# A change to a kernel

A Trainium2 kernel in raw Bass. Each change is traced through the code before it is run; then its result is given, and at the end why.

## The inputs

From the reference program:

~~~python
D_MODEL = 1024
BATCH = 1
SEQ = 512
DEPTH = 2
H_A = 8
D_A = 64
H_I = 4
D_I = 64
TOPK_MAX = 256
H_B = 4
D_B = 64
D_FF = 2816
CONV_W = 3
PLE_DIM = 256
ROPE_THETA = 10000.0
Q_BLOCK = 128
EPS = 1e-6
W_A = H_A * D_A
W_B = H_B * 2 * D_B
N_IN = W_A + D_A + D_A + H_I * D_I + D_I + H_I + 2 * (H_B * 2 * D_B) + W_B + 2 * D_MODEL
DEPTH_2 = 1
CHUNK = 64
N_PREV_CHUNKS = 8
BAND = (N_PREV_CHUNKS + 1) * CHUNK
HEAD_DIM = 64
N_HEADS_ATTN = 8
N_HEADS_RWKV = 8
D_ATTN = N_HEADS_ATTN * HEAD_DIM
D_RWKV = N_HEADS_RWKV * HEAD_DIM
REL_CLIP = 128
DECAY_LORA = 64
AAA_LORA = 64
MV_LORA = 32
GATE_LORA = 160
N_GROUPS = 4
EXPERTS_PER_GROUP = 8
N_EXPERTS = N_GROUPS * EXPERTS_PER_GROUP
TOP_K_IN_GROUP = 2
D_EXPERT = 256
D_PLE = 256
DEEPNORM_ALPHA = (2 * DEPTH_2) ** 0.25
DEEPNORM_BETA = (8 * DEPTH_2) ** -0.25
LN_EPS = 1e-5
GN_EPS = 64e-5
NEG_INF = -1e30
Q0 = 0
K0 = D_ATTN
V0 = 2 * D_ATTN
RW0 = 3 * D_ATTN
RW_COLS = 3 * D_RWKV + DECAY_LORA + AAA_LORA + GATE_LORA
def setup_inputs(seed=0):
    out = dict(first_inputs(seed))
    for name, value in second_inputs(seed + 1).items():
        if name != "x":
            out[name + "_2"] = value
    return out
def setup_inputs(seed=0):
    import zlib
    import numpy as np
    out = dict(_drawn_inputs(seed))
    spreads = {}
    factors = {'g_qa': 5.098,
     'g_ka': 5.593,
     'lam_q1': 2.971,
     'lam_k2': 2.721,
     'g_ple_norm': 3.547,
     'rel_bias_2': 44.139,
     'decay_up_2': 6.228,
     'aaa_base_2': 8.0,
     'k_k_2': 200.0,
     'k_a_2': 8.0,
     'r_k_2': 3.493,
     'gn_g_2': 30.923,
     'gn_b_2': 78.153,
     'router_grp_bias_2': 6.672,
     'router_exp_bias_2': 22.042}
    for name, (base, spread) in spreads.items():
        noise = np.random.default_rng([zlib.crc32(name.encode()), seed]).standard_normal(out[name].shape)
        drawn = base * np.exp(spread * noise) if base else spread * noise
        out[name] = __import__('jax').numpy.asarray(drawn.astype(out[name].dtype))
    for name, factor in factors.items():
        out[name] = (out[name] * factor).astype(out[name].dtype)
    return out
~~~

## The kernel

This version passes the check below. Parts that the changes do not touch are left out, as marked.

~~~python
import math
from contextlib import ExitStack
import numpy as np
import concourse.bass as bass
from concourse import mybir
F32 = mybir.dt.float32
F32R = mybir.dt.float32r
I32 = mybir.dt.int32
ALU = mybir.AluOpType
ACT = mybir.ActivationFunctionType
AX = mybir.AxisListType
E = mybir.EngineType
T = 512
D = 1024
# ... lines 15 to 20 left out
ALPHA = 2.0 ** 0.25
# ... lines 22 to 28 left out
PER_LAYER = 66
SECOND = 2 * PER_LAYER
HEADS = ["ki", "qi0", "qi1", "ka", "qb0", "qb1", "qb2", "qb3", "kb0", "kb1", "kb2", "kb3", "qa0", "qa1", "qa2", "qa3"]
def const_table():
    parts = {}
    out = []
    at = 0
# ... lines 36 to 58 left out
    put("tri", np.concatenate([s < t, s <= t], axis=1))
    put("lv1", (s // 2 == t // 2) & (s % 2 == 1) & (t % 2 == 0))
# ... lines 61 to 74 left out
    at = 0
# ... lines 76 to 86 left out
class Signal:
# ... lines 88 to 92 left out
    def inc(self, ins, event):
        assert self.order[self.sent] == event, (event, self.order[self.sent])
        self.sent += 1
        ins.then_inc(self.sem, self.step)
class Own:
    def __init__(self, sem):
        self.sem, self.n = sem, 0
    def inc(self, ins):
        self.n += 1
        ins.then_inc(self.sem, 1)
    def __call__(self):
        return self.sem, self.n
class Banks:
# ... lines 106 to 108 left out
        self.opened = [0] * len(aps)
        self.at = {}
    def plan(self, key, b):
        assert key not in self.at, key
        self.uses[b] += 1
        self.at[key] = (b, self.uses[b])
    def ap(self, key):
        return self.aps[self.at[key][0]]
# ... lines 117 to 119 left out
        self.opened[b] = n
# ... lines 121 to 123 left out
        self.opened[b] = max(self.opened[b], 1)
        return n == 1
    def full(self, key):
        b, n = self.at[key]
        return self.full_of[b], n
    def filled(self, ins, key):
        ins.then_inc(self.full_of[self.at[key][0]], 1)
# ... lines 131 to 133 left out
    def emptied(self, ins, key):
        ins.then_inc(self.free_of[self.at[key][0]], 1)
def program(nc, A, out, sizes, cparts, stop=None):
# ... lines 137 to 139 left out
    with ExitStack() as ctx:
# ... lines 141 to 148 left out
        at = here()
# ... lines 150 to 153 left out
        at = here()
# ... lines 155 to 157 left out
        at = here()
# ... lines 159 to 162 left out
        at = here()
# ... lines 164 to 167 left out
        at = here()
# ... lines 169 to 176 left out
        def C(name):
            a, b = cparts[name]
            return cst[:, a:b]
        def K(name, j=None):
            a, b = sp[name]
            return sml[:, a:b] if j is None else sml[:, a + j:a + j + 1]
        def A_(off, n):
            return ar[:, off:off + n]
        def A3(off, k, n=T):
            return ar[:, off:off + k * n].rearrange("p (k n) -> p k n", n=n)
        def R3(off, k, n=T):
            return arr[:, off:off + k * n].rearrange("p (k n) -> p k n", n=n)
        def tz(a, n=1):
            return tiny[:, a:a + n]
        def S_(i):
            return scr[:, i, :]
        def tt(ti):
            return slice(128 * ti, 128 * ti + 128)
        def bc(ap, shape):
            return ap.to_broadcast(shape)
        def part(t, n, n_cols):
            return t[:, n % 3, 0:sizes[n]].rearrange("p (k n) -> p k n", n=n_cols)
        blk2 = C("blk").rearrange("p (h d) -> p h d", h=2)[:, :, 0]
        ident, ones = C("ident"), C("ones")
        weight = tz(0, 8)
        SQ, ACC, U = [S_(0), S_(1)], S_(2), [S_(3), S_(4), S_(5)]
        def normcols(r):
            return tz(8 + 4 * (r % 2), 4)
# ... lines 205 to 211 stand in the diff
            bank.plan(("sum", r), 6)
            if r >= 6:
                bank.plan(("mean", r), 7)
                bank.plan(("var", r), 6)
                bank.plan(("var4", r), 6)
            bank.plan(("spread", r), 7)
        def plan_linear(name, n0, n_tiles, ring=4, at=[0]):
            for i in range(n_tiles):
                bank.plan((name, i), at[0] % ring)
                at[0] += 1
                block_end[n0 + i // 2] = (name, i)
        def plan_win(li):
            n0 = PER_LAYER * li
            at = 0
            for s in range(21):
                if s == 4:
                    for ti in range(4):
                        bank.plan(("wv", li, ti), at % 4)
                        at += 1
                    block_end[n0 + 2] = ("wv", li, 3)
                if s < 16:
                    bank.plan(("win", li, s), at % 4)
                    at += 1
                    block_end[n0 + (s // 2 if s < 4 else s // 2 + 1)] = ("win", li, s)
                elif s < 20:
# ... lines 237 to 247 left out
                if t is not None:
# ... lines 249 to 277 left out
        def cuts_at(m, s):
            if m == 2:
                half = [(8, 8), (20, 9), (32, 10)]
                half = [(p, SECOND + n) for p, n in half]
            else:
                half = [(16 * b + 8, PER_LAYER * m + 13 + b) for b in range(8)]
            return [n for p, n in half if pieces_by(m, s - 1) < p <= pieces_by(m, s)]
# ... lines 285 to 374 left out
        def plan_recurrence():
            ring = 0
            for stage in range(5):
                j = stage
                if j < 4:
# ... lines 380 to 383 left out
                    for name in PREP_BANKS:
# ... lines 385 to 510 left out
        pv = Signal(sem("pv"), [(x, j) for j in range(4) for x in
                                ("kkT", "lw", "cc", "tm", "t2", "kT", "s2", "krec", "aT", "PC", "R", "A", "BK", "e3p", "aT2",
                                 "kT3", "X", "XT1", "XT", "L2", "L4", "L8", "L16", "L32")])
# ... lines 514 to 553 left out
        HQ, RU, RL = [S_(6), S_(7), S_(8)], [S_(9), S_(10)], [S_(11), S_(12)]
# ... lines 555 to 586 left out
        WDX, GDX = S_(5), [S_(6), S_(8)]
        omu = tz(152, 15)
        hm = (C("blk")[:, 0:1], C("blk")[:, 64:65])
        LORA, SCAN_MASK, KSQ, S2, E1, E3 = [S_(0), S_(1)], S_(2), S_(3), S_(4), S_(5), S_(6)
        GU, GSQ, GS2, YB = S_(7), S_(8), [S_(9), S_(10), S_(11)], [S_(12 + i) for i in range(4)]
        XA, XB = (R3(5632, 4), R3(7680, 4)), (R3(9728, 4), R3(11776, 4))
        def c8(ap):
            return ap.rearrange("p (c t) -> p c t", c=8)
        def cells(ap, n):
            return [ap[:, 512 * i:512 * i + 512] for i in range(n)]
        class Place:
            def __init__(self, j):
                ca = cparts["cos"][0]
                flat = hT[:, :, :].rearrange("p k n -> p (k n)")
                if j % 2 == 0:
                    AR, two, three, self.BV, room, self.st = (A_(5632, 1024), A_(6656, 1024), A_(7680, 1536), A_(9216, 512),
                                                              A_(9728, 4096), A_(13824, 256))
                else:
                    AR, two, three, self.BV, room, self.st = (A_(0, 1024), A_(1024, 1024), cst[:, ca:ca + 1536],
                                                              A_(14080, 512), flat, A_(14592, 256))
                self.AR, self.AR4 = AR, AR.rearrange("p (c w t) -> p c w t", c=8, w=2)
                self.Bt, self.Kt = cells(two, 2)
                self.Bn, self.Kn, self.Vn = cells(three, 3)
                self.LR, self.MK = room[:, 0:1024], room[:, 1024:2048]
                self.LT = self.LR.rearrange("p (g w n) -> p g w n", g=8, w=2)[:, :, 0, :]
                self.X, self.XT, self.T1, self.Lm = cells(room[:, 2048:4096], 4)
# ... lines 613 to 619 stand in the diff
        places = [Place(j) for j in range(4)]
        def p_of(m):
            return (PP2, PH2, PL2) if m == 2 else (pp, ph, pl)
        def csq_at(r, k):
            return S_(7 + k)
        def qk_of(m, s, e):
            kind, ti, h = jobs[m][s]
            n = wide(ti)
            if kind == "b":
                r0 = 64 * e
                return (A_(QB + 512 * h, 512)[r0:r0 + 64, tt(ti)], A_(KB + 512 * h, 512)[r0:r0 + 64, 0:n],
                        C("causal")[:, 512 - n:512])
            r0 = 64 * (h % 2)
            if kind == "a":
                mask = C("causal")[:, 384:512] if ti == 0 else mb[:, ti, 0:n]
                return A_(QA + 512 * (h // 2), 512)[r0:r0 + 64, tt(ti)], A_(KA, 512)[r0:r0 + 64, 0:n], mask
            return (A_(QO + 512 * (h // 2), 512)[r0:r0 + 64, tt(ti)], A_(KO + 512 * (h // 2), 512)[r0:r0 + 64, 0:n],
                    bias[:, h, 512 - n:512])
        def p1_of(s):
            return P1[s % 4]
        def flat(ap):
            return ap.rearrange("p a b -> p (a b)")
        XE = [flat(scr[0:SLOT, 2 * i:2 * i + 2, :]) for i in range(3)]
        ACTED = [S_(6)[0:SLOT, 0:256], S_(6)[0:SLOT, 256:512]]
        LOWER, HIDDEN = S_(15)[0:SLOT, :], S_(16)[0:SLOT, :]
# ... lines 645 to 649 left out
        hf, hr = flat(hT[:, :, :]), flat(hTr[:, :, :])
        PARTS = ([(hf[:, 0:2048], hr[:, 0:2048])] + [(A_(2048 * i, 2048), arr[:, 2048 * i:2048 * i + 2048]) for i in range(4)] +
                 [(cst[:, a_:a_ + 2048], cstr[:, a_:a_ + 2048]), (hf[:, 2048:4096], hr[:, 2048:4096])])
# ... lines 653 to 655 left out
        class Experts:
            def __init__(self):
# ... lines 658 to 666 left out
                self.half = Signal(sem("e_half"), range(NT))
# ... lines 668 to 678 left out
            def used(self, i, part):
                b = self.bank(i)
                return self.half(i) if part == 0 else b.full(("hid", i)) if part == 1 else b.full(("dn", i, 1))
# ... lines 682 to 690 left out
        def R(a, n, x=None):
            return RO[:, a:a + n] if x is None else RO[:, a:a + n].rearrange("p (x y) -> p x y", x=x)
# ... lines 693 to 695 left out
        before, count_to = cm[:, 0:128], cm[:, 128:192]
# ... lines 697 to 712 left out
        def tensor_engine(pe):
            def opened(key, b=bank):
                if not b.first(key):
                    pe.wait_ge(*b.before(key))
                return b.ap(key)
# ... lines 718 to 752 left out
            def column_sums(key, src, cols, ready):
# ... lines 754 to 756 left out
                for ti in range(4):
                    mm = pe.matmul(ps[:, n * ti:n * ti + n], src[:, tt(ti)], cols, start=True, stop=True)
# ... lines 759 to 773 left out
            def norm_sums(r):
# ... lines 775 to 777 left out
                for src, when in ((ACC, added((r, 6))), (last, ready)):
                    pe.wait_ge(*when)
                    for ti in range(4):
                        mm = pe.matmul(ps[:, ti:ti + 1], src[:, tt(ti)], ones[:, 0:1], start=src is ACC and ti == 0,
                                       stop=src is not ACC, skip_group_check=True)
# ... lines 783 to 811 left out
            def first_projections(li):
# ... lines 813 to 823 left out
                for s in range(21):
# ... lines 825 to 869 left out
                    if t is not None:
# ... lines 871 to 873 left out
                    if t is not None:
# ... lines 875 to 884 left out
            def rotate(li, t):
                ps = opened(("rot", li, t))
                pe.wait_ge(*(bank.empty(("win", li, t))))
                mm = pe.matmul(ps, C("rot"), head_at(t), start=True, stop=True)
# ... lines 889 to 984 left out
            def branches(m, n0, xa, xb, ready):
                for j in range(4):
                    split(n0 + j)
                    w = weights(n0 + j, 256)
                    for i in range(2):
                        c = slice(128 * i, 128 * i + 128)
                        for which, src in ((0, xa), (1, xb)):
# ... lines 992 to 994 left out
                            tile(("branch", m, 2 * j + i, which), w, c,
                                 [(4 * which + k, src[0][:, k, :], src[1][:, k, :]) for k in range(4)])
# ... lines 997 to 1120 left out
        def vector_engine(dve):
# ... lines 1122 to 1148 left out
            def rms(r, gain):
# ... lines 1150 to 1152 left out
                for k in range(KT + 1):
                    if k < KT:
                        if k >= 3:
                            dve.wait_ge(*x((r, k - 3)))
                        ins = dve.scalar_tensor_tensor(out=U[k % 3], in0=hT[:, k, :], scalar=K(gain, k), in1=bank.ap(key),
                                                       op0=ALU.mult, op1=ALU.mult)
                        if k < KT - 1:
                            u_done.inc(ins, (r, k))
                        else:
                            bank.emptied(ins, key)
# ... lines 1163 to 1166 left out
            def layer_norm(r, gname, bname, j, split=True):
# ... lines 1168 to 1172 left out
                for k in range(KT):
                    ins = dve.tensor_tensor(hT[:, k, :], hT[:, k, :], bank.ap(key), ALU.add)
                    if k == KT - 1:
                        bank.emptied(ins, key)
                    else:
                        ctr.inc(ins, (r, k))
# ... lines 1179 to 1197 left out
            def first_projections(li):
# ... lines 1199 to 1205 left out
                for s in range(21):
# ... lines 1207 to 1235 left out
                    if gi is not None:
# ... lines 1237 to 1241 left out
                        src = bank.ap(key)[:, 0:32].rearrange("p (t h) -> p t h", t=4)[:, :, 0:n]
                        query = gi % 2
                        bank.emptied(dve.tensor_scalar(cols, src, 1.0 if query else 1.0 / 64, 64 * EPS if query else EPS,
# ... lines 1245 to 1247 left out
                    if gi is not None:
# ... lines 1249 to 1256 left out
                    if t is not None:
# ... lines 1258 to 1262 left out
            def score(li, i):
# ... lines 1264 to 1268 left out
                if h == 0:
                    dve.wait_ge(*bank.empty(("wv", li, ti)))
                    ins = dve.tensor_scalar(m, RL[i % 2][:, 0:n], w_, None, ALU.mult)
                else:
                    dve.wait_ge(*scored((li, i - 1)))
                    ins = dve.scalar_tensor_tensor(out=m, in0=RL[i % 2][:, 0:n], scalar=w_, in1=m, op0=ALU.mult, op1=ALU.add)
                scored.inc(ins, (li, i))
            def choose(li):
                for ti in (1, 2, 3):
# ... lines 1278 to 1281 left out
                    v.inc(dve.tensor_tensor(m, m, C("causal")[:, 512 - n:512], ALU.add))
# ... lines 1283 to 1292 left out
                    v.inc(dve.tensor_tensor(m, m, C("causal")[:, 512 - n:512], ALU.add))
                    yield
            def rope(li, t):
                dst = head_at(t)
# ... lines 1297 to 1299 left out
                bank.emptied(dve.tensor_tensor(u, bank.ap(key), C("sin"), ALU.mult), key)
                dve.wait_ge(*bank.empty(key))
                dve.wait_ge(*cosd((li, t)))
                if not is_key(t):
                    turned.inc(dve.tensor_tensor(dst, dst, u, ALU.add), (li, t))
                    return
                v.inc(dve.tensor_tensor(dst, dst, u, ALU.add))
# ... lines 1307 to 1309 left out
                bank.emptied(dve.tensor_tensor(dst, dst, bank.ap(key), ALU.mult), key)
# ... lines 1311 to 1315 left out
            def attention(m, pick):
                todo = jobs[m]
                for s in range(len(todo) + 6):
                    for n in cuts_at(m, s):
                        cuts_to(n)
                    if s < len(todo):
                        kind, ti, h = todo[s]
                        for e in range(2 if kind == "b" else 1):
# ... lines 1324 to 1326 left out
                            dst = P2[s % 2] if e else p1_of(s)
# ... lines 1328 to 1337 left out
                            bank.emptied(dve.tensor_tensor_reduce(dst[:, 0:n], bank.ap(key)[:, 0:n], mask, scale_of(m, s, e),
# ... lines 1339 to 1418 left out
            def out_linear(name, n0, r, alpha):
                for k in range(8):
# ... lines 1421 to 1424 left out
                    if alpha:
                        ins = dve.scalar_tensor_tensor(out=hT[:, k, :], in0=hT[:, k, :], scalar=ALPHA, in1=bank.ap(key),
                                                       op0=ALU.mult, op1=ALU.add)
                    else:
                        ins = dve.tensor_tensor(hT[:, k, :], bank.ap(key), hT[:, k, :], ALU.add)
                    bank.emptied(ins, key)
# ... lines 1431 to 1477 left out
            def ple(m, n0, r):
                for k in range(8):
# ... lines 1480 to 1487 left out
                    if m < 2:
                        ins = dve.tensor_tensor(hT[:, k, :], hT[:, k, :], s, ALU.add)
                    else:
                        ins = dve.scalar_tensor_tensor(out=hT[:, k, :], in0=hT[:, k, :], scalar=ALPHA, in1=s,
                                                       op0=ALU.mult, op1=ALU.add)
                    ple_h.inc(ins, (m, k))
# ... lines 1494 to 1521 left out
            dve.tensor_tensor(bias[:, :, 448:512], bias[:, :, 448:512], bc(C("chunk").unsqueeze(1), [128, 8, 64]),
# ... lines 1523 to 1540 left out
            def tail():
                def center(r, ti, src, dst):
                    if r == 8:
                        ins = dve.tensor_scalar(lcol(r, ti, 2), lcol(r, ti, 0), -1.0 / D, None, ALU.mult)
                    else:
                        ins = dve.tensor_scalar(lcol(r, ti, 2), lcol(r, ti, 0), lcol(r, ti, 1), -1.0 / D, ALU.add, ALU.mult)
                    meaned.inc(ins, (r, ti))
# ... lines 1548 to 1550 left out
                    v.inc(dve.scalar_tensor_tensor(out=dst, in0=src, scalar=lcol(r, ti, 2), in1=LN_G[r],
                                                   op0=ALU.add, op1=ALU.mult))
                def finish(r, ti, src, dst):
                    col = lcol(r, ti, 4)
                    dve.wait_ge(*spreadsq((r, ti)))
                    varied.inc(dve.tensor_scalar(col, lcol(r, ti, 3), 1.0 / D, LN_EPS, ALU.mult, ALU.add), (r, ti))
                    dve.wait_ge(*rooted((r, ti)))
                    v.inc(dve.reciprocal(col, col))
                    dve.wait_ge(*v())
                    normed.inc(dve.scalar_tensor_tensor(out=dst, in0=src, scalar=col, in1=LN_B[r], op0=ALU.mult, op1=ALU.add),
# ... lines 1561 to 1616 left out
        def scalar_engine(act):
# ... lines 1618 to 1635 left out
            def high(event, k, src, ready):
                act.wait_ge(*ready)
                xh.inc(act.activation(XH[:, k, :], src, ACT.Copy), event)
# ... lines 1639 to 1644 left out
            def rms(r, between=None):
                root(("sum", r), normcols(r), nroot, r)
                for k in range(KT):
                    high((r, k), k, U[k % 3], u_ready(r, k))
                    if between is not None and k == 0:
# ... lines 1650 to 1662 left out
            def first_projections(li):
# ... lines 1664 to 1671 left out
                for s in range(21):
# ... lines 1673 to 1694 left out
                    if gi is not None:
# ... lines 1696 to 1705 left out
            def attention(m):
                todo = jobs[m]
                for s in range(len(todo) + 6):
                    for n in cuts_at(m, s):
                        cuts_to(n)
                    if s < len(todo):
                        kind, ti, h = todo[s]
                        n = wide(ti)
                        for e in range(2 if kind == "b" else 1):
                            dst = P2[s % 2] if e else p1_of(s)
                            c, c_sum, _ = unit(m, s, e)
                            act.wait_ge(*bank.empty(("qk", m, s, e)))
                            sexp.inc(act.activation(dst[:, 0:n], dst[:, 0:n], ACT.Exp, scale=-1.0, bias=c, accum_out=c_sum),
# ... lines 1719 to 1728 left out
                    if 0 <= s - 3 < len(todo) and todo[s - 3][2] == (3 if todo[s - 3][0] == "b" else 7):
# ... lines 1730 to 1732 left out
                        src = bank.ap(key).rearrange("p (h n) -> p h n", h=4)
# ... lines 1734 to 1738 left out
                        elif kind == "a":
                            oa_hi.inc(act.activation(oah[:, :, tt(ti)], src, ACT.Copy), (m, ti))
                        else:
                            bank.emptied(act.activation(ya[:, :, tt(ti)], src, ACT.Copy), key)
# ... lines 1743 to 1908 left out
        def pool_engine(pool):
            pool.wait_ge(c_in, 16)
            for li in layers:
                for t in range(16):
                    pool.wait_ge(*bank.full(("rot", li, t)))
                    cosd.inc(pool.tensor_tensor(head_at(t), head_at(t), C("cos"), ALU.mult), (li, t))
# ... lines 1915 to 1981 left out
        def tensor_recurrence(pe, opened, split, weights, xs, spread_heads, beside):
# ... lines 1983 to 1997 left out
            def small(key, lhs, rhs):
                ps = opened(key)
                for c in range(8):
                    for h in range(2):
                        pr = 64 * (c % 2)
                        col = 64 * (2 * (c // 2) + h)
                        mm = pe.matmul(ps[pr:pr + 64, col:col + 64], lhs[pr:pr + 64, col:col + 64],
                                       rhs[pr:pr + 64, col:col + 64], start=True, stop=True)
                bank.filled(mm, key)
            def prep(j):
                p = places[j]
                lora = LORA[j % 2]
                pe.wait_ge(lora_in[j % 2], 16 * (j // 2 + 1))
                pe.wait_ge(*pa("wd"))
                for name, r0 in (("lowd", 0), ("lowa", 64)):
                    ps = opened((name, j))
                    mm = pe.matmul(ps, lora[r0:r0 + 64, 0:128], WD[r0:r0 + 64, :], start=True, stop=True)
                    bank.filled(mm, (name, j))
                yield
                ps = opened(("kksum", j))
                pe.wait_ge(*pa(("ksq", j)))
                for ti in range(4):
                    mm = pe.matmul(ps[:, 2 * ti:2 * ti + 2], KSQ[:, tt(ti)], blk2, start=True, stop=True)
                bank.filled(mm, ("kksum", j))
                yield
                spread_heads(("kkspread", j), p.kcols.rearrange("p (t h) -> p t h", t=4), pv(("krec", j)))
                ps = opened(("bonus", j))
                mm = pe.matmul(ps, C("blk"), S2, start=True, stop=True)
# ... lines 2026 to 2040 stand in the diff
                    pe.wait_ge(*pv((ready, j)))
                    for i in range(4):
# ... lines 2043 to 2058 stand in the diff
                    pe.wait_ge(*pv((f"L{m}", j)))
                    if m > 2:
                        pe.wait_ge(*bank.empty((f"i{m // 2}c", j)))
                    small((f"i{m}a", j), p.Lm, p.X)
                    yield
                    pe.wait_ge(*bank.empty((f"i{m}a", j)))
                    if m < 32:
                        small((f"i{m}b", j), p.XT, p.T1)
                    small((f"i{m}c", j), p.T1, p.XT)
                    yield
            def scan(j):
                p = places[j]
                y = bank.ap(("y", j))
                for c in range(8):
                    pr = 64 * (c % 2)
                    cp = c // 2
                    S0 = p.S[c % 2]
                    vn_ = p.Vn[pr:pr + 64, 128 * cp:128 * cp + 128]
                    if c == 0:
                        pe.wait_ge(*bank.empty(("i32c", j)))
                    ps = opened(("sa", j, c))
                    o = ps[pr:pr + 64, 0:128]
                    if c:
                        pe.matmul(o, p.AR4[:, c, 0, :], S0, start=True, stop=False, skip_group_check=True)
                    for h in range(2):
                        hr = 64 * h
                        col = 128 * (2 * cp + h)
                        mm = pe.matmul(o[:, hr:hr + 64], p.MK[pr:pr + 64, col:col + 64], vn_[:, hr:hr + 64],
                                       start=c == 0, stop=True, skip_group_check=True)
                    bank.filled(mm, ("sa", j, c))
                    yield
                    ps = opened(("sb", j, c))
                    for h in range(2):
                        col = 64 * (2 * cp + h)
                        mm = pe.matmul(ps[pr:pr + 64, 128 + 64 * h:192 + 64 * h], p.XT[pr:pr + 64, col:col + 64],
                                       GU[pr:pr + 64, 64 * h:64 * h + 64], start=True, stop=True)
                    bank.filled(mm, ("sb", j, c))
# ... lines 2096 to 2110 stand in the diff
                        col = 128 * (2 * cp + h)
                        pe.matmul(o, u[:, hr:hr + 64], p.LR[pr:pr + 64, col + 64:col + 128], start=c == 0, stop=False,
                                  skip_group_check=True)
                        mm = pe.matmul(o, vn_[:, hr:hr + 64], p.MK[pr:pr + 64, col + 64:col + 128], start=False, stop=True,
                                       skip_group_check=True)
                    if c == 7:
                        bank.filled(mm, ("y", j))
                    yield
                ps = opened(("gsum", j))
                pe.wait_ge(*bank.empty(("y", j)))
                mm = pe.matmul(ps, C("blk"), p.YT, start=True, stop=True)
                bank.filled(mm, ("gsum", j))
                yield
                ps = opened(("gvar", j))
                pe.wait_ge(*sa(("gsq", j)))
                for ti in range(4):
                    mm = pe.matmul(ps[:, 2 * ti:2 * ti + 2], GSQ[:, tt(ti)], blk2, start=True, stop=True)
                bank.filled(mm, ("gvar", j))
                yield
                spread_heads(("gspread", j), p.gcols.rearrange("p (t h) -> p t h", t=4), sv(("grec", j)))
                yield
                ps = opened(("gout", j))
                pe.wait_ge(*pa("gd1"))
                pe.matmul(ps, LORA[j % 2][:, 128:256], GD[:, 0, :], start=True, stop=False)
                mm = pe.matmul(ps, LORA[j % 2][0:32, 256:384], GD[0:32, 1, :], start=False, stop=True)
                bank.filled(mm, ("gout", j))
# ... lines 2137 to 2160 left out
        def vector_low(dve, i):
            rows = 32 if i == 2 else 128
            dst = [WDX, *GDX][i][0:rows, :]
            dve.wait_ge(*pa(f"lo{i}"))
            bank.emptied(dve.scalar_tensor_tensor(out=dst[:, 1:T], in0=bank.ap(("lo", i))[0:rows, 0:T - 1],
                                                  scalar=K("mu", 12 + i)[0:rows, :], in1=dst[:, 1:T],
                                                  op0=ALU.mult, op1=ALU.add), ("lo", i))
        def scalar_recurrence(act, cuts_to, gate):
            def shifted(dst, key, col, event, rows=128):
                act.wait_ge(*bank.full(key))
                pa.inc(act.activation(dst, bank.ap(key)[0:rows, :], ACT.Identity, scale=tz(152 + col)[0:rows, :]), event)
# ... lines 2172 to 2181 left out
            def prep(j):
# ... lines 2183 to 2188 left out
                for i, (dst, x) in enumerate(((p.rT, "r"), (p.kT, "k"), (p.vT, "v"))):
                    shifted(dst, ("rkv", j, i), 4 * i + j, (x, j))
                for name, dst, base in (("lowd", p.lw, "dbase"), ("lowa", p.aT, "abase")):
                    key = (name, j)
                    act.wait_ge(*bank.full(key))
                    bank.emptied(act.activation(dst, bank.ap(key), ACT.Sigmoid, bias=K(base, j)), key)
                yield
                act.wait_ge(*pv(("kkT", j)))
                pa.inc(act.activation(KSQ, p.kkT, ACT.Square), ("ksq", j))
                yield
                act.wait_ge(*bank.empty(("kksum", j)))
                pa.inc(act.activation(p.kcols, p.kcols, ACT.Sqrt), ("kroot", j))
                act.wait_ge(*pv(("tm", j)))
                pa.inc(act.activation(E1, p.cc, ACT.Exp), ("e1", j))
                pa.inc(act.activation(p.tm, p.tm, ACT.Exp), ("e2", j))
                pa.inc(act.activation(E3, p.cc, ACT.Exp, scale=-1.0), ("e3", j))
# ... lines 2205 to 2207 left out
                for name, dst in (("tB", p.Bn), ("tK", p.Kn), ("tV", p.Vn)):
                    key = (name, j)
                    act.wait_ge(*bank.full(key))
                    bank.emptied(act.activation(dst, bank.ap(key), ACT.Copy), key)
# ... lines 2212 to 2214 left out
                for m in (2, 4, 8, 16, 32):
                    key = (f"i{m}a", j)
                    act.wait_ge(*bank.full(key))
                    bank.emptied(act.activation(p.T1, bank.ap(key), ACT.Copy), key)
                    yield
                    yield
            def scan(j):
                p = places[j]
                for c in range(8):
                    pr = 64 * (c % 2)
                    for x, a in (("sa", 0), ("sb", 128)):
                        key = (x, j, c)
                        act.wait_ge(*bank.full(key))
                        bank.emptied(act.activation(GU[pr:pr + 64, a:a + 128], bank.ap(key)[pr:pr + 64, a:a + 128],
# ... lines 2229 to 2252 left out
                if stage == 0:
                    cuts_to(rk_block(0) + 2)
                for k in range(STEPS[stage]):
                    if 0 < stage < 4 and k in (2, 7):
                        cuts_to(rk_block(stage) + k // 4 + 2)
                    for b in gate_blocks_half(stage, k):
                        cuts_to(gate_block(b) + 2)
                    next(behind, None)
                    if stage in (0, 4) or k >= 6:
                        next(ahead, None)
                    for g_ in gates_done(stage, k):
                        gate(2, g_)
            act.wait_ge(*bank.empty(("gout", 3)))
            xab_hi.inc(act.activation(XB[0][:, 3, :], yr[:, 3, :], ACT.Copy), ("b", 3))
        def vector_recurrence(dve, cuts_to):
            for g_ in range(max(0, GATE_TILES[0] - 3), GATE_TILES[0]):
                dve.wait_ge(*gate_w[g_ % 4]((2, g_)))
            v.inc(dve.memset(SCAN_MASK, 1.0))
            dve.wait_ge(*v())
            v.inc(dve.memset(c8(SCAN_MASK)[:, :, 0:1], 0.0))
            def shifted(dst, key, col, event, rows=128):
                dve.wait_ge(*pa(event))
                bank.emptied(dve.scalar_tensor_tensor(out=dst[:, 1:T], in0=bank.ap(key)[0:rows, 0:T - 1],
                                                      scalar=K("mu", col)[0:rows, :], in1=dst[:, 1:T],
                                                      op0=ALU.mult, op1=ALU.add), key)
# ... lines 2278 to 2283 stand in the diff
                    shifted(dst, ("rkv", j, i), 4 * i + j, (x, j))
                v.inc(dve.memset(p.st, 0.0))
                dve.wait_ge(*bank.empty(("rkv", j, 1)))
                pv.inc(dve.tensor_scalar(p.kkT, p.kT, K("kk", j), None, ALU.mult), ("kkT", j))
                yield
                dve.wait_ge(*bank.empty(("lowd", j)))
                pv.inc(dve.tensor_scalar(p.lw, p.lw, -math.exp(-0.5), None, ALU.mult), ("lw", j))
                dve.wait_ge(*pv(("lw", j)))
                pv.inc(dve.tensor_tensor_scan(p.cc, SCAN_MASK, p.lw, 0.0, ALU.mult, ALU.add), ("cc", j))
                dve.wait_ge(*pv(("cc", j)))
                pv.inc(dve.tensor_tensor(p.tm, p.cc, p.lw, ALU.subtract), ("tm", j))
                yield
                dve.wait_ge(*bank.full(("kksum", j)))
                bank.emptied(dve.tensor_scalar(p.kcols, bank.ap(("kksum", j))[:, 0:8], 1e-24, None, ALU.max), ("kksum", j))
                dve.wait_ge(*bank.empty(("lowa", j)))
                pv.inc(dve.tensor_scalar(S2, p.aT, -1.0, K("ka", j), ALU.add, ALU.mult), ("t2", j))
                dve.wait_ge(*pv(("t2", j)))
                pv.inc(dve.scalar_tensor_tensor(out=p.kT, in0=S2, scalar=1.0, in1=p.kT, op0=ALU.add, op1=ALU.mult), ("kT", j))
                dve.wait_ge(*pv(("kT", j)))
                pv.inc(dve.scalar_tensor_tensor(out=S2, in0=p.rT, scalar=K("rk", j), in1=p.kT, op0=ALU.mult, op1=ALU.mult),
                       ("s2", j))
                dve.wait_ge(*pa(("kroot", j)))
                pv.inc(dve.reciprocal(p.kcols, p.kcols), ("krec", j))
                yield
                key = ("kkspread", j)
                dve.wait_ge(*bank.full(key))
                bank.emptied(dve.tensor_tensor(p.kkT, p.kkT, bank.ap(key), ALU.mult), key)
                dve.wait_ge(*bank.empty(key))
                pv.inc(dve.tensor_tensor(p.aT, p.aT, p.kkT, ALU.mult), ("aT", j))
                dve.wait_ge(*pa(("e1", j)))
                pv.inc(dve.tensor_copy(p.PC, c8(E1)[:, :, 63]), ("PC", j))
                pv.inc(dve.tensor_tensor(p.AR4[:, :, 1, :], c8(p.rT), c8(E1), ALU.mult), ("R", j))
                dve.wait_ge(*pa(("e2", j)))
                pv.inc(dve.scalar_tensor_tensor(out=p.AR4[:, :, 0, :], in0=c8(p.kkT), scalar=-1.0, in1=c8(p.tm),
                                                op0=ALU.mult, op1=ALU.mult), ("A", j))
                key = ("bonus", j)
                dve.wait_ge(*bank.full(key))
# ... lines 2321 to 2330 stand in the diff
                dve.wait_ge(*pv(("e3p", j)))
# ... lines 2332 to 2353 stand in the diff
                pv.inc(dve.tensor_tensor(c8(p.XT), c8(p.XT), m8("eye"), ALU.add), ("XT", j))
                pv.inc(dve.tensor_tensor(c8(p.Lm), p.LT, m8("lt2"), ALU.mult), ("L2", j))
                yield
                for m in (2, 4, 8, 16, 32):
                    if m < 32:
                        dve.wait_ge(*bank.full((f"i{m}a", j)))
                        pv.inc(dve.tensor_tensor(c8(p.Lm), p.LT, m8(f"lt{2 * m}"), ALU.mult), (f"L{2 * m}", j))
                    yield
                    for x, dst in (("b", p.X), ("c", p.XT)):
                        if x == "c" or m < 32:
                            key = (f"i{m}{x}", j)
                            dve.wait_ge(*bank.full(key))
                            dve.wait_ge(*pv(("XT", j)))
                            if m > 2:
                                dve.wait_ge(*bank.empty((f"i{m // 2}c", j)))
                            bank.emptied(dve.tensor_tensor(dst, dst, bank.ap(key), ALU.add), key)
                    yield
            def scan(j):
                p = places[j]
                for c in range(8):
                    yield
                    yield
                    key = ("sc", j, c)
                    S0, S1 = p.S[c % 2], p.S[(c + 1) % 2]
                    dve.wait_ge(*bank.full(key))
                    if c:
                        dve.wait_ge(*bank.empty(("sc", j, c - 1)))
                    for h in range(2):
                        hr = 64 * h
                        d = (slice(hr, hr + 64), slice(hr, hr + 64))
                        ps = bank.ap(key)[hr:hr + 64, 256 + hr:320 + hr]
                        if c:
                            ins = dve.scalar_tensor_tensor(out=S1[d], in0=S0[d], scalar=p.PC[hr:hr + 64, c:c + 1], in1=ps,
                                                           op0=ALU.mult, op1=ALU.add)
                        else:
                            ins = dve.tensor_copy(S1[d], ps)
                    bank.emptied(ins, key)
# ... lines 2391 to 2415 left out
            def low(dst, src, event):
                dve.wait_ge(*xab_hi(event))
                i = event[1]
                xab_lo.inc(dve.tensor_tensor(dst[1][:, i, :], src, dst[0][:, i, :].bitcast(F32), ALU.subtract), event)
# ... lines 2420 to 2486 left out
        def tensor_router(pe, opened, embed_some):
# ... lines 2488 to 2500 left out
            for x_ in range(8):
                ti, half = divmod(x_, 2)
                ps = opened(("token", x_))
                for k in range(4):
                    mm = pe.transpose(ps[:, tt(k)], hT[:, 4 * half + k, tt(ti)], ident)
# ... lines 2506 to 2531 left out
        def scalar_router(act):
            act.wait_ge(*bank.full(("route", 0)))
            bank.emptied(act.activation(lgT, bank.ap(("route", 0))[0:36, :], ACT.Copy), ("route", 0))
            for x_ in range(8):
                ti, half = divmod(x_, 2)
# ... lines 2537 to 2541 left out
                bank.emptied(act.activation(xn[:, ti, 512 * half:512 * half + 512], bank.ap(key), ACT.Copy), key)
            act.wait_ge(*routed("dd"))
            act.activation(dd, dd, ACT.Exp).then_inc(dexp, 1)
        def vector_router(dve):
            def vv(ins):
                v.inc(ins)
                dve.wait_ge(*v())
            def told(ins, event):
                routed.inc(ins, event)
                dve.wait_ge(*routed(event))
            def w4(a, n):
                return bc(a.unsqueeze(2), [128, 4, n])
# ... lines 2554 to 2560 left out
            bank.emptied(dve.tensor_tensor(lg, bank.ap(key)[:, 0:144].rearrange("p (x y) -> p x y", x=4),
                                           bc(K("rbias").unsqueeze(1), [128, 4, 36]), ALU.add), key)
            dve.wait_ge(*bank.empty(key))
            vv(dve.tensor_reduce(gm, gl, AX.X, ALU.max))
            vv(dve.tensor_tensor(gd, gl, w4(gm, 4), ALU.subtract))
            told(dve.tensor_scalar(oh, gd, 0.0, None, ALU.is_equal), "gd")
            vv(dve.tensor_tensor(eq, oh, bc(C("gidx").unsqueeze(1), [128, 4, 4]), ALU.mult))
            vv(dve.tensor_reduce(mx, eq, AX.X, ALU.max))
            vv(dve.tensor_tensor(oh, eq, w4(mx, 4), ALU.is_equal))
            vv(dve.tensor_scalar(oh, oh, -1.0, 1.0e30, ALU.add, ALU.mult))
            for g_ in range(4):
                ins = dve.tensor_tensor(me[:, :, 8 * g_:8 * g_ + 8], el[:, :, 8 * g_:8 * g_ + 8], w4(oh[:, :, g_], 8), ALU.add)
            vv(ins)
            def first_of(dst, src, m, last):
                vv(dve.tensor_reduce(m, src, AX.X, ALU.max))
                vv(dve.tensor_tensor(qq, src, w4(m, 32), ALU.is_equal))
                vv(dve.tensor_tensor(qq, qq, bc(C("eidx").unsqueeze(1), [128, 4, 32]), ALU.mult))
                vv(dve.tensor_reduce(mx, qq, AX.X, ALU.max))
                last(dve.tensor_tensor(dst, qq, w4(mx, 32), ALU.is_equal))
# ... lines 2580 to 2585 left out
            vv(dve.tensor_reduce(gs, gd, AX.X, ALU.add))
# ... lines 2587 to 2604 left out
            told(dve.tensor_reduce(extra[0:32, 0:1], steps[0:32, 0, :], AX.X, ALU.add), "extra")
# ... lines 2606 to 2610 left out
            for c_, one in ((0, oa), (1, ob)):
                vv(dve.tensor_tensor(prod, one, rank, ALU.mult))
                vv(dve.tensor_reduce(place[:, 4 * c_:4 * c_ + 4], prod, AX.X, ALU.add))
            vv(dve.tensor_tensor(steps, bc(place.unsqueeze(2), [128, 8, 7]), bc(levels.unsqueeze(1), [128, 8, 7]), ALU.is_ge))
            vv(dve.tensor_reduce(over_, steps, AX.X, ALU.add))
# ... lines 2616 to 2621 left out
            vv(dve.tensor_reduce(owned, prod[:, 0, :], AX.X, ALU.add))
            told(dve.tensor_scalar(owned, owned, 31.0, None, ALU.min), "own")
            for c_, one in ((0, oa), (1, ob)):
                vv(dve.tensor_tensor(prod, one, bc(basis[:, 0:32].unsqueeze(1), [128, 4, 32]), ALU.mult))
                vv(dve.tensor_reduce(tile_[:, 4 * c_:4 * c_ + 4], prod, AX.X, ALU.add))
                vv(dve.tensor_tensor(prod, one, bc(C("eidx").unsqueeze(1), [128, 4, 32]), ALU.mult))
                vv(dve.tensor_reduce(some[:, 4 * c_:4 * c_ + 4], prod, AX.X, ALU.add))
# ... lines 2629 to 2639 left out
            for x_ in range(8):
                dve.tensor_scalar(onehot_p[:, x_, :], count_to, place[:, x_:x_ + 1], None, ALU.is_equal)
                ins = dve.tensor_scalar(onehot_t[:, x_, :], tile_to, tile_[:, x_:x_ + 1], pair[:, x_:x_ + 1],
                                        ALU.is_equal, ALU.mult)
            routed.inc(ins, "onehot")
# ... lines 2645 to 2653 left out
        def tensor_experts(pe, opened, tiles):
# ... lines 2655 to 2662 left out
            def hidden(i):
# ... lines 2664 to 2666 left out
                for q in range(4):
# ... lines 2668 to 2676 left out
                    if q == 1:
                        moe.half.inc(mm, i)
# ... lines 2679 to 2883 left out
        opened, tensor_tail = tensor_parts
# ... lines 2885 to 3024 left out
    tiles = {
        "lora": lora,
        "bias": np.ascontiguousarray(bias.transpose(1, 0, 2).reshape(128, -1)),
        "consts": consts,
        "small": small,
        "xT": np.ascontiguousarray(W["x"][0].T.reshape(8, 128, 512).transpose(1, 0, 2)),
# ... lines 3031 to 3046 left out
    tiles, sizes, cparts = lay_out(inputs)
# ... lines 3048 to 3057 left out
~~~

## The check

Each version is built for the chip and then run in the instruction-level simulator with its race detector on. The run must end, and the outputs must be finite and agree with the reference within bounds. A version can fail by a data race, a semaphore race, a deadlock, NaN or inf, wrong values, a read of memory that it has not written, or a refusal by the build. The simulator fills memory that was never written with NaN and refuses most reads of bytes that still belong to an earlier tile.

## Change 1, to the kernel above

~~~diff
--- before.py
+++ after.py
@@ -205,7 +205,7 @@
         aps = [ctx.enter_context(nc.psum_tensor(f"bank{i}", [128, T], F32))[:, :] for i in range(8)]
         bank = Banks(aps, [sem(f"full{i}") for i in range(8)], [sem(f"free{i}") for i in range(8)])
         block_end = {}
-        PREP_BANKS = ["lowd", "lowa", "kksum", "kkspread", "bonus", "X0", "tB", "tK", "tV", "LR0", "LR1", "MK0", "MK1"]
+        PREP_BANKS = ["lowd", "lowa", "kksum", "kkspread", "bonus", "X00", "X01", "tB", "tK", "tV", "LR0", "LR1", "MK0", "MK1"]
         for m in (2, 4, 8, 16, 32):
             PREP_BANKS += [f"i{m}a"] + ([f"i{m}b"] if m < 32 else []) + [f"i{m}c"]
         def plan_norm(r):
@@ -613,7 +613,6 @@
                 self.rT, self.kT, self.vT, self.lw, self.cc, self.aT, self.kkT, self.tm = cells(room, 8)
                 self.YT = self.Bt
                 self.S = [self.st[:, 0:128], self.st[:, 128:256]]
-                self.Bz, self.Kz = (self.Bt, self.T1), (self.Kt, self.Lm)
                 self.PC = tz(168 + 8 * (j % 2), 8)
                 self.kcols = tz(184, 8)
                 self.gcols = tz(192, 8)
@@ -2026,15 +2025,15 @@
                 bank.filled(mm, ("bonus", j))
                 yield
                 yield
-                ps = opened(("X0", j))
+                ps = [opened((f"X0{h}", j)) for h in range(2)]
                 pe.wait_ge(*pv(("BK", j)))
                 for c in range(8):
                     for h in range(2):
-                        pr = 64 * (c % 2)
-                        col = 64 * (2 * (c // 2) + h)
-                        mm = pe.matmul(ps[pr:pr + 64, col:col + 64], p.AR4[:, c, 0, :], p.Bz[h][:, 64 * c:64 * c + 64],
-                                       start=True, stop=True)
-                bank.filled(mm, ("X0", j))
+                        pr, hr, col = 64 * (c % 2), 64 * h, 64 * (c // 2)
+                        mm = pe.matmul(ps[h][pr:pr + 64, col:col + 64], p.AR4[hr:hr + 64, c, 0, :],
+                                       p.Bt[hr:hr + 64, 64 * c:64 * c + 64], start=True, stop=True)
+                        if c == 7:
+                            bank.filled(mm, (f"X0{h}", j))
                 yield
                 for name, src, ready in (("tB", p.aT, "aT2"), ("tK", p.kT, "kT3"), ("tV", p.vT, "kT3")):
                     ps = opened((name, j))
@@ -2043,16 +2042,15 @@
                         mm = pe.transpose(ps[:, tt(i)], src[:, tt(i)], ident)
                     bank.filled(mm, (name, j))
                 yield
-                for name, lhs in (("LR", p.Bz), ("MK", p.Kz)):
-                    for half in range(2):
-                        ps = opened((f"{name}{half}", j))
-                        for c in range(4 * half, 4 * half + 4):
-                            for h in range(2):
-                                pr = 64 * (c % 2)
-                                col = 128 * (2 * (c // 2 - 2 * half) + h)
-                                mm = pe.matmul(ps[pr:pr + 64, col:col + 128], lhs[h][:, 64 * c:64 * c + 64],
-                                               p.AR[:, 128 * c:128 * c + 128], start=True, stop=True)
-                        bank.filled(mm, (f"{name}{half}", j))
+                for name, lhs in (("LR", p.Bt), ("MK", p.Kt)):
+                    ps = [opened((f"{name}{h}", j)) for h in range(2)]
+                    for c in range(8):
+                        for h in range(2):
+                            pr, hr, col = 64 * (c % 2), 64 * h, 128 * (c // 2)
+                            mm = pe.matmul(ps[h][pr:pr + 64, col:col + 128], lhs[hr:hr + 64, 64 * c:64 * c + 64],
+                                           p.AR[hr:hr + 64, 128 * c:128 * c + 128], start=True, stop=True)
+                            if c == 7:
+                                bank.filled(mm, (f"{name}{h}", j))
                 yield
                 yield
                 for m in (2, 4, 8, 16, 32):
@@ -2096,15 +2094,19 @@
                     yield
                     u = GU[pr:pr + 64, 128:256]
                     ps = opened(("sc", j, c))
-                    o = ps[:, 256:384]
-                    pe.matmul(o, p.Bn[pr:pr + 64, 128 * cp:128 * cp + 128], u, start=True, stop=False)
-                    mm = pe.matmul(o, p.Kn[pr:pr + 64, 128 * cp:128 * cp + 128], vn_, start=False, stop=True)
+                    for lhs, rhs in ((p.Bn, u), (p.Kn, vn_)):
+                        for h in range(2):
+                            hr = 64 * h
+                            mm = pe.matmul(ps[hr:hr + 64, 256 + hr:320 + hr], lhs[pr:pr + 64, 128 * cp + hr:128 * cp + hr + 64],
+                                           rhs[:, hr:hr + 64], start=lhs is p.Bn, stop=lhs is p.Kn)
                     bank.filled(mm, ("sc", j, c))
                     if c == 0:
                         opened(("y", j))
                     else:
-                        pe.matmul(y[:, 64 * c:64 * c + 64], S0, p.AR4[:, c, 1, :], start=True, stop=False,
-                                  skip_group_check=True)
+                        for h in range(2):
+                            hr = 64 * h
+                            pe.matmul(y[hr:hr + 64, 64 * c:64 * c + 64], S0[hr:hr + 64, hr:hr + 64],
+                                      p.AR4[hr:hr + 64, c, 1, :], start=True, stop=False, skip_group_check=True)
                     for h in range(2):
                         hr = 64 * h
                         o = y[hr:hr + 64, 64 * c:64 * c + 64]
@@ -2278,6 +2280,8 @@
             def m8(name):
                 return bc(C(name).unsqueeze(1), [128, 8, 64])
             tri = bc(C("tri").unsqueeze(1), [128, 4, 128])
+            def of_head(ap, h):
+                return ap.rearrange("p (c h n) -> p c h n", c=4, h=2)[:, :, h, :]
             def prep(j):
                 p = places[j]
                 for i, (dst, x) in enumerate(((p.rT, "r"), (p.kT, "k"), (p.vT, "v"))):
@@ -2321,10 +2325,8 @@
                 bank.emptied(dve.tensor_tensor(p.BV, bank.ap(key), p.vT, ALU.mult), key)
                 dve.wait_ge(*pa(("e3", j)))
                 dve.wait_ge(*pv(("A", j)))
-                for src, dst in ((p.aT, p.Bz), (p.kT, p.Kz)):
-                    for h in range(2):
-                        ins = dve.scalar_tensor_tensor(out=dst[h], in0=src, scalar=hm[h], in1=E3, op0=ALU.mult, op1=ALU.mult)
-                pv.inc(ins, ("BK", j))
+                dve.tensor_tensor(p.Bt, p.aT, E3, ALU.mult)
+                pv.inc(dve.tensor_tensor(p.Kt, p.kT, E3, ALU.mult), ("BK", j))
                 yield
                 dve.wait_ge(*pv(("BK", j)))
                 pv.inc(dve.tensor_tensor(c8(E3), c8(E3), bc(p.PC.unsqueeze(2), [128, 8, 64]), ALU.mult), ("e3p", j))
@@ -2332,22 +2334,24 @@
                 pv.inc(dve.tensor_tensor(p.aT, p.aT, E3, ALU.mult), ("aT2", j))
                 pv.inc(dve.tensor_tensor(p.kT, p.kT, E3, ALU.mult), ("kT3", j))
                 yield
-                key = ("X0", j)
-                dve.wait_ge(*bank.full(key))
-                bank.emptied(dve.tensor_tensor(c8(p.X), c8(bank.ap(key)), m8("lv1"), ALU.mult), key)
+                for h in range(2):
+                    key = (f"X0{h}", j)
+                    dve.wait_ge(*bank.full(key))
+                    bank.emptied(dve.tensor_tensor(of_head(p.X, h), bank.ap(key)[:, 0:256].rearrange("p (c n) -> p c n", c=4),
+                                                   bc(C("lv1").unsqueeze(1), [128, 4, 64]), ALU.mult), key)
                 dve.wait_ge(*bank.empty(key))
                 pv.inc(dve.tensor_tensor(c8(p.X), c8(p.X), m8("eye"), ALU.add), ("X", j))
                 yield
-                def masked(name, dst, half):
-                    key = (f"{name}{half}", j)
+                def masked(name, dst, h):
+                    key = (f"{name}{h}", j)
                     dve.wait_ge(*bank.full(key))
-                    bank.emptied(dve.tensor_tensor(dst[:, 512 * half:512 * half + 512].rearrange("p (g n) -> p g n", g=4),
-                                                   bank.ap(key).rearrange("p (g n) -> p g n", g=4), tri, ALU.mult), key)
-                for half in range(2):
-                    masked("LR", p.LR, half)
-                yield
-                for half in range(2):
-                    masked("MK", p.MK, half)
+                    bank.emptied(dve.tensor_tensor(of_head(dst, h), bank.ap(key).rearrange("p (c n) -> p c n", c=4), tri,
+                                                   ALU.mult), key)
+                for h in range(2):
+                    masked("LR", p.LR, h)
+                yield
+                for h in range(2):
+                    masked("MK", p.MK, h)
                 dve.wait_ge(*bank.empty(("LR1", j)))
                 pv.inc(dve.tensor_tensor(c8(p.XT), p.LT, m8("lt1"), ALU.mult), ("XT1", j))
                 dve.wait_ge(*pv(("XT1", j)))
~~~

### Trace

1. The hunks in order.
   - `PREP_BANKS`: "X0" becomes "X00", "X01". One more PSUM use is planned per pair j.
   - `Place`: `Bz`, `Kz` are dropped, so `T1` and `Lm` no longer hold masked copies.
   - PE prep: X0 goes to two banks, one per head, with K=64 operands from `p.Bt` and `p.AR4`.
   - PE prep: LR and MK banks are split by head instead of by half.
   - PE scan: sc becomes four 64x64 products. The state term of y becomes two K=64 products on the diagonal blocks of `S0`.
   - DVE: `of_head` is added. BK writes `Bt`, `Kt` with two `tensor_tensor`.
   - DVE: X00/X01, LR and MK are evacuated per head through `of_head`.

2. Bank plan. Does a bank have two open uses at once? X00 and X01 are adjacent in `PREP_BANKS`, as are LR0/LR1 and MK0/MK1. The loop `for name in PREP_BANKS:` plans them, and its body is left out, so the ring size is not shown. The list order equals the order of the `opened` calls: bonus, X00, X01, tB, tK, tV, LR0, LR1, MK0, MK1. With any ring of two or more, adjacent names get different banks. Take the tightest ring, two. X00 and X01 then wait for kkspread and bonus, both emptied by DVE before ("BK", j). LR0 and LR1 wait for tK and tV, which ScalarE empties with its copies. MK0 and MK1 wait for LR0 and LR1, which DVE empties before it asks for MK. No wait needs a later fill, so the earlier opening creates no cycle on the printed lines.

3. X0 fill. For c=0: pr=0, col=0; h=0 writes `ps[0][0:64, 0:64]` from rows 0:64, and h=1 writes `ps[1][0:64, 0:64]` from rows 64:128. For c=3: pr=64, col=64. For c=7: pr=64, col=192. Each bank has columns 0:256 written on all 128 partitions. Both operands start at hr, so the row tile agrees. Old masked operand h was zero outside head h's rows, so contraction over 64 rows gives the same sum. `filled` at c == 7 sits on each bank's last matmul. The Trainium skill's TensorE page says matmuls complete in program order, so that increment covers the seven earlier ones. While DVE reads X00, PE may still write X01, but in another bank.

4. X0 read. `bank.ap(key)[:, 0:256]` as (4, 64) matches the fill. `of_head(p.X, h)` splits 512 as c=4, h=2, n=64, so c'=1, h=1 lands at 128+64=192. The old column for c=2, h=1 was 64*(2+1)=192. The same holds at the end: c'=3, h=1 gives 448. `lv1` was used as a 64-wide mask by `m8`, so the [128, 4, 64] broadcast fits. The following `bank.empty(key)` has key X01, but the eye add also reads head 0. The X00 write precedes on DVE, and the wait is on a later DVE completion on that strict FIFO engine. X00 is thereby finished.

5. LR and MK. For h=1, c=5: pr=64, col=256, output `ps[1][64:128, 256:384]`, rhs `p.AR[64:128, 640:768]`. All 512 columns are written. The evacuation splits 1024 as (4, 2, 128): c'=2, h=1 goes to 640. The old half-1 bank placed c=5, h=1 at 128*(2*(2-2)+1)=128, plus 512 = 640. Equal. `tri` is 4x128, matching `(c n)`.

6. Do the new strided writes hit a live cell? `LR` overlaps cells 0 and 1 (`rT`, `kT`), `MK` cells 2 and 3 (`vT`, `lw`). Masking LR0 now writes part of `kT`, where the old half 0 wrote only `rT`. The last reader of `kT` is the tK transpose, issued on PE before LR0's matmuls, and `bank.full(LR0)` comes from a later PE matmul completing. `vT` is read by tV before that too. `rT` and `lw` are consumed by earlier DVE work. Writing `X` over `cc` follows the e3 wait. No live bytes are hit.

7. Removed writes to `T1` and `Lm`. Who writes them before their first read now? ScalarE writes `T1` from `i2a`, and `i2b`/`i2c` wait for that bank to be empty. DVE writes `Lm` at "L2", and PE waits on `pv(("L2", j))`. These writers are unchanged. An even place's older PE reads of `T1` precede the new `i2a` fill in PE order, so the overwrite is ordered. A search of the printed lines finds no remaining use of `Bz` or `Kz`; omitted lines are not judged.

8. BK. `Bt` gets aT*E3 and `Kt` gets kT*E3, both 512 wide. They wait on `pa("e3")` and `pv("A")`; "aT" and "kT" are earlier in that same signal. Only `Kt` increments, but it is the second of two in DVE order, so PE's BK wait covers both. The later E3 scaling waits BK as before. The old version applied the head mask here; now the row slices in steps 3 and 5 do it. All SBUF operands start at partition 0.

9. sc. c=0: pr=0. (`Bn`, u), h=0 writes `ps[0:64, 256:320]` with start; h=1 writes `ps[64:128, 320:384]` with start; `Kn` then adds to both. Is the first group's bit state destroyed by the second start? The PSUM page of the Trainium skill confines clearing to the bank times quadrants written: quadrants 0-1 for h=0, 2-3 for h=1. So the sums survive. `lhs is p.Bn` compares the stored attribute with itself, giving start True then False, stop False then True. All four use row tile pr. DVE reads exactly `[hr:hr+64, 256+hr:320+hr]`, so no unwritten PSUM is read. Two groups are open together in one bank without `skip_group_check`. They lie on disjoint quadrants, the region rule of the chip; how the simulator checks groups is not printed and stays a small risk.

10. y state term. c=1: `S0` is the second state, hr=0 gives `y[0:64, 64:128]`, hr=64 gives `y[64:128, 64:128]`. The old 128-row product included off-diagonal blocks of `S0`. `memset(p.st, 0.0)` zeroes them and the scan writes only `d`, the diagonal blocks, so dropping them keeps the value; `sa` still reads the full state, also defined. Starts clear the two quadrant pairs once each, without erasing earlier columns' data. The u and vn_ products use start False for c>0 and accumulate on columns whose bits were just set. At c=7 columns 448:512 behave alike. Since sc fill comes before y, does DVE overwrite `S0` while y reads it? sc(c) writes S1, the other half. S0's half is rewritten at sc(c+1), whose fill follows y's matmuls on PE. Ordered.

11. Row tiles in y. At c=1, h=0 state uses rows 0:64 into quadrants 0-1. Two matmuls later the u product uses rows 64:128 into the same quadrants. The skill warns that different row tiles writing one bank × quadrant at once collide on silicon. Whether these overlap there is not settled by the code. The check is by simulator; accumulation order follows PE program order and all these writes are on one queue. This is a real hazard on hardware, but no printed line shows the check failing on it.

12. Generators. PE prep keeps the same number of yields, and so does DVE prep, since `yield` between LR and MK remains. `pv` order is untouched. XT1 waits on LR1 emptied, and LR0 precedes on DVE, so all of `p.LT` is ready.

13. Weighing. Layout, coverage, masks and semaphores all close. The riskiest access is the y/sc accumulation with split tiles. It closes numerically by the zero off-diagonals from `dve.memset(p.st, 0.0)` and by quadrant-wise clearing. The residual doubts are the same-bank row tiles and the group check. The forecast is a pass.

Verdict before the run: it passes the check (chance of passing: 78 in 100).

### Result

The version failed with a data race.

~~~text
PsumBankConflict: PSUM bank conflict (core 0): PE WRITE(bank7) and the earlier PE WRITE(bank7) both use PSUM bank 7, partitions 0-31, and nothing orders them: the earlier instruction is PE instruction #8733 and engine PE is only synchronized with PE instructions through #8716. PSUM collision: two Tensor Engine matmuls from different row tiles (stationary operands at SBUF partitions 0 and 64, tiling mode 64x64) write the same PSUM bank quadrant (partitions 0-63 and 0-63) without ordering. The PE array runs different row tiles of one tiling mode concurrently; on trn2 this is NRT error 1004 (PSUM_COLLISION) at 4 or more fp32 columns per matmul and silently wrong sums at 1-2 columns.
Prior Instruction I-10324 :  PE Matmult out=[dt.float32@bank7_set+64:[[512, 64], [1, 64]]] in=[dt.float32@arena_set+5824:[[15120, 64], [1, 64]], dt.float32@arena_set+13952:[[15120, 64], [1, 64]]] start_tensor_calc=True stop_tensor_calc=False tile_size=(64, 64) tile_position=(0, 0) 
Current Instruction I-10326 :  PE Matmult out=[dt.float32@bank7_set+64:[[512, 64], [1, 64]]] in=[dt.float32@arena_set+977472:[[15120, 64], [1, 64]], dt.float32@scr_set+560768:[[8704, 64], [1, 64]]] start_tensor_calc=False stop_tensor_calc=False tile_size=(64, 64) tile_position=(64, 0) 
~~~

## Trying a fix

Step 11 named this hazard but judged it harmless to the check. At `c` = 1, I-10324 is the state product at row tile 0 and I-10326 the `u` product at row tile 64, both in bank7, partitions 0-63. The state term needs one full-row product.

~~~diff
--- before.py
+++ after.py
@@ -2104,8 +2104,6 @@
                         opened(("y", j))
                     else:
-                        for h in range(2):
-                            hr = 64 * h
-                            pe.matmul(y[hr:hr + 64, 64 * c:64 * c + 64], S0[hr:hr + 64, hr:hr + 64],
-                                      p.AR4[hr:hr + 64, c, 1, :], start=True, stop=False, skip_group_check=True)
+                        pe.matmul(y[:, 64 * c:64 * c + 64], S0, p.AR4[:, c, 1, :], start=True, stop=False,
+                                  skip_group_check=True)
                     for h in range(2):
                         hr = 64 * h
~~~

The state product again spans all 128 rows, so no 64-row state tile runs beside `u` and `vn_`, which share row tile `pr`. The original passed with this sequence, and zero off-diagonal blocks keep the values. X0, LR and MK use one row tile per bank, and each `sc` use one `pr`, so they should not repeat the fault. The remaining risk is a later conflict or ordering fault in left-out lines; a pass is likely. Chance of passing: 87 in 100.

The patched version passed the check.

The pass confirms that the 128-row state product clears the collision, and that no second fault stood behind it in this check; the patched version was not run on a chip. The patch cures the fault: it adds no wait and takes away the clashing row tile. It gives up one part of the change, the split of the y state term by head. The try's sentence that the state term "needs one full-row product" says too much: a wait of PE on the completion of the state products, placed before the `u` products, would also supply the missing ordering. That form was not run. X0, LR, MK and sc keep their 64-row products, tested only together.

## Why change 1 failed

The deciding rule is in the message and on the Trainium skill's PSUM page: different row tiles of one tiling mode may not write one bank × quadrant without ordering, and queue order does not supply it. For even c from 2 the other head clashes, in partitions 64-127. Before the change the state term was one 128-row product, which is no 64x64 row tile. At 64 fp32 columns per matmul, the message gives error 1004 for a chip.

The trace in hindsight. Step 11 found the pair, then set it aside: "The check is by simulator; accumulation order follows PE program order and all these writes are on one queue." The check runs with its race detector on, and nothing printed exempts two writes on the PE queue. The step also called the overlap "not settled by the code". The printed code has no wait between the state products and the u products, and `hr` differs from `pr` for one head at every c from 1 to 7.

Step 10 covered accumulation bits, values and the overwrite of `S0`, but not the row tiles of the y writes. Step 13 then called the collision a residual doubt when it was the deciding fault. Step 9 checked the row tile of sc correctly (all at pr). Step 3 did not say why X0 is safe: each head's bank receives one row tile only.

To carry over. When a full-height matmul is split into products of fewer rows, list for each PSUM bank and quadrant the start partition of the operands of every matmul that writes it. Two writes from different row tiles of one tiling mode to one bank and quadrant can collide, and the check refuses them, unless a wait of PE for the earlier one to complete or an explicit drain of PE orders them. This holds even on the one PE queue and in one accumulation.
